# Feed-forward opening: reordered first chunk, a deeper weight look-ahead mode, and an earlier second-norm row update

A Trainium2 kernel in Tile, reviewed for correctness before it was run.

## The reference

~~~python
import jax
import jax.numpy as jnp
from jax import lax
import numpy as np
D_MODEL = 2048
BATCH = 1
SEQ = 256
DEPTH = 1
CHUNK = 64
N_HEADS_M = 4
HEAD_DIM_M = 256
D_M = N_HEADS_M * HEAD_DIM_M
N_HEADS_SB = 8
HEAD_DIM_SB = 128
D_SB = N_HEADS_SB * HEAD_DIM_SB
CONV_W = 4
D_FF = 5632
D_PLE = 256
Q_BLOCK = 128
ALPHA = (2.0 * DEPTH) ** 0.25
BETA = (8.0 * DEPTH) ** -0.25
LN_EPS = 1e-5
NEG_BIG = -1e30
F_BIAS_LO = 3.0
F_BIAS_HI = 6.0
IN_COLS = 4 * D_M + 2 * N_HEADS_M + 3 * D_SB + 2 * D_MODEL
kernel_name = "hybrid_mlstm_stickbreaking_macaron_deepnorm"
def _layer_norm(x, g, b):
    xf = x.astype(jnp.float32)
    mu = jnp.mean(xf, axis=-1, keepdims=True)
    var = jnp.mean(jnp.square(xf - mu), axis=-1, keepdims=True)
    return ((xf - mu) * lax.rsqrt(var + LN_EPS) * g + b).astype(x.dtype)
def _head_norm(h, g):
    mu = jnp.mean(h, axis=-1, keepdims=True)
    var = jnp.mean(jnp.square(h - mu), axis=-1, keepdims=True)
    return (h - mu) * lax.rsqrt(var + LN_EPS) * g
def _swiglu(x, w1, w3, w2):
    return (jax.nn.silu(x @ w1) * (x @ w3)) @ w2
def _causal_conv(x, w):
    s = x.shape[1]
    xp = jnp.pad(x, ((0, 0), (CONV_W - 1, 0), (0, 0)))
    out = xp[:, 0:s] * w[0]
    for j in range(1, CONV_W):
        out = out + xp[:, j:j + s] * w[j]
    return out
def _split_cols(proj):
    sizes = [D_M, D_M, D_M, D_M, N_HEADS_M, N_HEADS_M, D_SB, D_SB, D_SB, D_MODEL, D_MODEL]
    offs = np.cumsum(sizes)[:-1].tolist()
    return jnp.split(proj, offs, axis=-1)
def _heads(t, nh):
    b, s, _ = t.shape
    return t.reshape(b, s, nh, -1).transpose(0, 2, 1, 3).astype(jnp.float32)
def _mlstm_chunkwise(q, k, v, log_i, log_f):
    bsz, nh, s, dh = q.shape
    nc = s // CHUNK
    def to_chunks(t):
        return jnp.moveaxis(t.reshape(bsz, nh, nc, CHUNK, *t.shape[3:]), 2, 0)
    xs = (to_chunks(q), to_chunks(k), to_chunks(v), to_chunks(log_i), to_chunks(log_f))
    causal = jnp.tril(jnp.ones((CHUNK, CHUNK), dtype=bool))
    def step(carry, inp):
        c_prev, n_prev, m_prev = carry
        qc, kc, vc, ic, fc = inp
        b = jnp.cumsum(fc, axis=-1)
        d_log = jnp.where(causal, b[..., :, None] - b[..., None, :] + ic[..., None, :], NEG_BIG)
        inter_log = b + m_prev[..., None]
        m_t = jnp.maximum(jnp.max(d_log, axis=-1), inter_log)
        scores = jnp.einsum('bhtk,bhsk->bhts', qc, kc) * jnp.exp(d_log - m_t[..., None])
        inter_scale = jnp.exp(inter_log - m_t)
        num = (jnp.einsum('bhts,bhsv->bhtv', scores, vc)
               + inter_scale[..., None] * jnp.einsum('bhtk,bhvk->bhtv', qc, c_prev))
        den = jnp.sum(scores, axis=-1) + inter_scale * jnp.einsum('bhtk,bhk->bht', qc, n_prev)
        h = num / jnp.maximum(jnp.abs(den), jnp.exp(-m_t))[..., None]
        g = b[..., -1]
        w_log = g[..., None] - b + ic
        m_new = jnp.maximum(g + m_prev, jnp.max(w_log, axis=-1))
        w = jnp.exp(w_log - m_new[..., None])
        decay = jnp.exp(g + m_prev - m_new)
        c_new = decay[..., None, None] * c_prev + jnp.einsum('bhs,bhsv,bhsk->bhvk', w, vc, kc)
        n_new = decay[..., None] * n_prev + jnp.einsum('bhs,bhsk->bhk', w, kc)
        return (c_new, n_new, m_new), h
    init = (jnp.zeros((bsz, nh, dh, dh), jnp.float32),
            jnp.zeros((bsz, nh, dh), jnp.float32),
            jnp.full((bsz, nh), NEG_BIG, jnp.float32))
    _, h = lax.scan(step, init, xs)
    return jnp.moveaxis(h, 0, 2).reshape(bsz, nh, s, dh)
def _stick_breaking(q, k, v):
    s, dh = q.shape[2], q.shape[3]
    scale = dh ** -0.5
    outs = []
    for t0 in range(0, s, Q_BLOCK):
        end = t0 + Q_BLOCK
        z = jnp.einsum('bhtd,bhsd->bhts', q[:, :, t0:end], k[:, :, :end]) * scale
        tpos = t0 + jnp.arange(Q_BLOCK)
        spos = jnp.arange(end)
        strict = spos[None, :] < tpos[:, None]
        log_one_minus = jnp.where(strict, jax.nn.log_sigmoid(-z), 0.0)
        cum = jnp.cumsum(log_one_minus, axis=-1)
        rem = cum[..., -1:] - cum
        att = jnp.where(strict, jnp.exp(jax.nn.log_sigmoid(z) + rem), 0.0)
        outs.append(jnp.einsum('bhts,bhsd->bhtd', att, v[:, :, :end]))
    return jnp.concatenate(outs, axis=2)
def _hybrid_mixer(x, w_in, b_gates, conv_w, norm_g, w_up_m, w_up_sb, w_out):
    bsz, s, _ = x.shape
    proj = x @ w_in
    mq, mk, mv, mo, mi, mf, sq, sk, sv, ga, gb = _split_cols(proj)
    qk = jax.nn.silu(_causal_conv(jnp.concatenate([mq, mk], axis=-1), conv_w))
    q_m, k_m = jnp.split(qk, 2, axis=-1)
    log_i = (mi + b_gates[:N_HEADS_M]).astype(jnp.float32).transpose(0, 2, 1)
    log_f = jax.nn.log_sigmoid((mf + b_gates[N_HEADS_M:]).astype(jnp.float32)).transpose(0, 2, 1)
    h = _mlstm_chunkwise(_heads(q_m, N_HEADS_M),
                         _heads(k_m, N_HEADS_M) * (HEAD_DIM_M ** -0.5),
                         _heads(mv, N_HEADS_M), log_i, log_f)
    h = _head_norm(h.transpose(0, 2, 1, 3), norm_g.astype(jnp.float32).reshape(N_HEADS_M, HEAD_DIM_M))
    y_m = (h.reshape(bsz, s, D_M) * jax.nn.sigmoid(mo.astype(jnp.float32))).astype(x.dtype)
    y_sb = _stick_breaking(_heads(sq, N_HEADS_SB), _heads(sk, N_HEADS_SB), _heads(sv, N_HEADS_SB))
    y_sb = y_sb.transpose(0, 2, 1, 3).reshape(bsz, s, D_SB).astype(x.dtype)
    merged = jax.nn.sigmoid(ga) * (y_m @ w_up_m) + jax.nn.sigmoid(gb) * (y_sb @ w_up_sb)
    return merged @ w_out
def setup_inputs(seed: int = 0) -> dict:
    key = jax.random.key(seed)
    ks = jax.random.split(key, 24)
    f32 = jnp.float32
    def nrm(k, shape, scale):
        return jax.random.normal(k, shape, f32) * scale
    col_scale = jnp.concatenate([
        jnp.ones((2 * D_M,), f32), jnp.full((D_M,), BETA, f32),
        jnp.ones((D_M + 2 * N_HEADS_M + 2 * D_SB,), f32), jnp.full((D_SB,), BETA, f32),
        jnp.ones((2 * D_MODEL,), f32)])
    f_bias = jnp.linspace(F_BIAS_LO, F_BIAS_HI, N_HEADS_M, dtype=f32)
    b_gates_m = jnp.concatenate([nrm(ks[5], (DEPTH, N_HEADS_M), 0.1),
                                 f_bias[None, :] + nrm(ks[6], (DEPTH, N_HEADS_M), 0.1)], axis=-1)
    return {
        "x": nrm(ks[0], (BATCH, SEQ, D_MODEL), 1.0),
        "p": nrm(ks[1], (DEPTH, BATCH, SEQ, D_PLE), 1.0),
        "ffn1_w1": nrm(ks[2], (DEPTH, D_MODEL, D_FF), D_MODEL ** -0.5),
        "ffn1_w3": nrm(ks[3], (DEPTH, D_MODEL, D_FF), D_MODEL ** -0.5),
        "ffn1_w2": nrm(ks[4], (DEPTH, D_FF, D_MODEL), BETA * D_FF ** -0.5),
        "ln1_g": 1.0 + nrm(ks[7], (DEPTH, D_MODEL), 0.02),
        "ln1_b": nrm(ks[8], (DEPTH, D_MODEL), 0.02),
        "w_in": nrm(ks[9], (DEPTH, D_MODEL, IN_COLS), D_MODEL ** -0.5) * col_scale,
        "b_gates_m": b_gates_m,
        "conv_m": nrm(ks[10], (DEPTH, CONV_W, 2 * D_M), CONV_W ** -0.5),
        "norm_m": 1.0 + nrm(ks[11], (DEPTH, D_M), 0.02),
        "w_up_m": nrm(ks[12], (DEPTH, D_M, D_MODEL), BETA * D_M ** -0.5),
        "w_up_sb": nrm(ks[13], (DEPTH, D_SB, D_MODEL), BETA * D_SB ** -0.5),
        "w_out": nrm(ks[14], (DEPTH, D_MODEL, D_MODEL), BETA * D_MODEL ** -0.5),
        "ln2_g": 1.0 + nrm(ks[15], (DEPTH, D_MODEL), 0.02),
        "ln2_b": nrm(ks[16], (DEPTH, D_MODEL), 0.02),
        "ffn2_w1": nrm(ks[17], (DEPTH, D_MODEL, D_FF), D_MODEL ** -0.5),
        "ffn2_w3": nrm(ks[18], (DEPTH, D_MODEL, D_FF), D_MODEL ** -0.5),
        "ffn2_w2": nrm(ks[19], (DEPTH, D_FF, D_MODEL), BETA * D_FF ** -0.5),
        "ln3_g": 1.0 + nrm(ks[20], (DEPTH, D_MODEL), 0.02),
        "ln3_b": nrm(ks[21], (DEPTH, D_MODEL), 0.02),
        "w_ple_gate": nrm(ks[22], (DEPTH, D_MODEL, D_MODEL), D_MODEL ** -0.5),
        "w_ple_proj": nrm(ks[23], (DEPTH, D_PLE, D_MODEL), D_PLE ** -0.5),
    }
def reference(x, p, ffn1_w1, ffn1_w3, ffn1_w2, ln1_g, ln1_b, w_in, b_gates_m, conv_m, norm_m,
              w_up_m, w_up_sb, w_out, ln2_g, ln2_b, ffn2_w1, ffn2_w3, ffn2_w2, ln3_g, ln3_b,
              w_ple_gate, w_ple_proj):
    for i in range(DEPTH):
        x = _layer_norm(ALPHA * x + 0.5 * _swiglu(x, ffn1_w1[i], ffn1_w3[i], ffn1_w2[i]), ln1_g[i], ln1_b[i])
        mix = _hybrid_mixer(x, w_in[i], b_gates_m[i], conv_m[i], norm_m[i], w_up_m[i], w_up_sb[i], w_out[i])
        x = _layer_norm(ALPHA * x + mix, ln2_g[i], ln2_b[i])
        x = _layer_norm(ALPHA * x + 0.5 * _swiglu(x, ffn2_w1[i], ffn2_w3[i], ffn2_w2[i]), ln3_g[i], ln3_b[i])
        x = x + jax.nn.sigmoid(x @ w_ple_gate[i]) * (p[i] @ w_ple_proj[i])
    return x
_drawn_inputs = setup_inputs
def setup_inputs(seed=0):
    import zlib
    import numpy as np
    out = dict(_drawn_inputs(seed))
    spreads = {}
    factors = {'ln1_g': 3.088,
     'ln1_b': 2.885,
     'norm_m': 8.0,
     'ln2_g': 3.022,
     'ln2_b': 3.196,
     'ln3_g': 3.201,
     'ln3_b': 3.073}
    for name, (base, spread) in spreads.items():
        noise = np.random.default_rng([zlib.crc32(name.encode()), seed]).standard_normal(out[name].shape)
        drawn = base * np.exp(spread * noise) if base else spread * noise
        out[name] = jnp.asarray(drawn.astype(out[name].dtype))
    for name, factor in factors.items():
        out[name] = (out[name] * factor).astype(out[name].dtype)
    return out
~~~

## The kernel before

This version passed the check below.

Parts that the change does not touch are left out, as marked.

~~~python
import heapq
from contextlib import ExitStack
import concourse.bass as bass
import concourse.tile as tile
from concourse import mybir
from concourse._compat import with_exitstack
F32 = mybir.dt.float32
F32R = mybir.dt.float32r
ACT = mybir.ActivationFunctionType
ALU = mybir.AluOpType
P = 128
S = 256
TT = S // P
D = 2048
FF = 5632
HM, DM = 4, 256
HS, DS = 8, 128
PLE = 256
ALPHA = 2.0 ** 0.25
EPS = 1e-5
COL = 512
PAGES = 51
TEMP_BUFS = 6
SEED_AHEAD = 5
HELD = {"ffn": (12, 6), "mix": (6, 6), "woven": (10, 6), "wide": (12, 6)}
RAW_EDGE, SPLIT_EDGE = 4, 11
EDGE = 6
SB_GROUPS = ((8, 9, 2, 3), (10, 11, 4, 5), (12, 13, 6, 7), (14, 15))
AHEAD = 3
PSUM_BUFS = 8
SKEW = 6
HEAD = 2
LAG = 12
TURNED = 30
WARM = 5
WARM2 = 6
TURN_GAP = 3.4
BANK_GAP = 3.0
STICK_GAP = 12.0
GATED_GAP = 16.0
DELAY = {
    "away": 5.0, "sig": 5.0, "form": 10.0, "form_step": 8.0, "ln_turn": 3.6, "ln_step": 2.1, "gb": 14.0, "h": 8.0, "silu": 6.0, "late": 9.0, "last": 5.0, "rest": 0.0, "mt": 3.2,
    "sbt": 4.6, "g0": 3.0, "g1": 4.0, "g2": 12.0, "cv0": 1.0, "cv1": 5.0, "cv2": 1.3,
    "m0": 4.0, "m1": 4.0, "m2": 2.0, "m3": 4.6, "m4": 4.6, "sa": 1.4, "s0": 6.5, "s1a": 4.0, "s1": 4.5, "s2": 3.0, "s3": 5.0, "s4": 5.5,
}
class Sched:
    def __init__(self):
        self.now = 0.0
        self.heap = []
        self.count = 0
        self.slots = []
    def spawn(self, gen, delay=0.0):
        self.count += 1
        heapq.heappush(self.heap, (self.now + delay, self.count, gen))
    def slot(self, delay, gap):
        due = self.now + delay
        for t in sorted(self.slots):
            if abs(t - due) < gap - 1e-9:
                due = t + gap
        self.slots = [t for t in self.slots if t > self.now - gap] + [due]
        return due - self.now
    def spaced(self, gen, delay, gap):
        self.spawn(gen, self.slot(delay, gap))
    def step(self):
        due, _, gen = heapq.heappop(self.heap)
        try:
            delay = next(gen)
        except StopIteration:
            return
        self.count += 1
        heapq.heappush(self.heap, (max(due, self.now) + delay, self.count, gen))
    def run(self):
        while self.heap and self.heap[0][0] <= self.now + 1e-9:
            self.step()
    def until(self, ready):
        while not ready():
            assert self.heap, "nothing left to run"
            self.step()
class ActT:
    def __init__(self, alloc, forms=None, later=False):
        self.alloc, self.soon = alloc, forms is not None and not later
        self.forms, self.whole = forms, {}
        self.tiles = {}
        self.left = {}
    def get(self, c, tt):
        if (c, tt) not in self.tiles:
            self.tiles[c, tt] = self.alloc()
            self.left[c, tt] = 4
        return self.tiles[c, tt]
    def mark(self, c, tt, n):
        self.left[c, tt] -= n
    def ready(self, c, tt):
        return self.left.get((c, tt)) == 0
def columns(name):
    if name != "w_in":
        return None
    sq, gates = 4 * DM * HM + 2 * HM, 4 * DM * HM
    out = [((c, COL),) for c in range(0, gates, COL)] + [((gates, 2 * HM + 2 * DS),)]
    for heads in SB_GROUPS:
        out.append(tuple((sq + h * DS, 2 * DS) for h in heads[::2]))
    return out + [((c, COL),) for c in range(sq + 2 * HS * DS, sq + 3 * HS * DS + 2 * D, COL)]
def laid_out(a, groups):
    import numpy as np
    rows, cols = a.shape
    parts = []
    for ranges in groups or [((c, COL),) for c in range(0, cols, COL)]:
        b = np.concatenate([a[:, c:c + n] for c, n in ranges], axis=1)
        parts.append(b.reshape(rows // (2 * P), 2, P, -1).transpose(0, 2, 1, 3).ravel())
    return np.concatenate(parts)
class Laid:
    def __init__(self, flat, rows, groups, cols=0):
        self.flat, self.at = flat, {}
        at = 0
        for ranges in groups or [((c, COL),) for c in range(0, cols, COL)]:
            n = sum(k for _, k in ranges)
            self.at[ranges] = at, n
            at += rows * n
    def page(self, r, col0, cols):
        at, n = self.at[tuple(col0) if isinstance(col0, list) else ((col0, cols),)]
        assert n == cols and r % (2 * P) == 0
        at += r * n
        return self.flat[at:at + 2 * P * n].rearrange("(p k c) -> p k c", k=2, c=n)
def whole(page):
    return page.rearrange("p k c -> p (k c)")
class Raw:
    def __init__(self, src, cols):
        self.src, self.cols, self.tile, self.early = src, cols, None, False
class Weight:
    def __init__(self, raw, loads, frees, make=None, after=None):
# ... lines 130 to 140 left out
class Mode:
    def __init__(self, name):
        self.name = name
def weave(main, side):
    n = sum(u.cols for u in main if isinstance(u, Unit))
    out, at, seen = [], 0, 0
    for u in main:
        out.append(u)
        if isinstance(u, Unit):
            seen += u.cols
            while at < len(side) and at * n < seen * len(side):
                out.append(side[at])
                at += 1
    return out
def flat(pairs):
    return [u for p in pairs for u in p]
def skewed(pairs):
    return [p[0] for p in pairs] + [p[1] for p in pairs]
@with_exitstack
def kernel_body(
    ctx: ExitStack,
    tc: tile.TileContext,
    x, ffn1_w1, ffn1_w3, ffn1_w2, ln1_g, ln1_b, w_in, b_gates_m,
    w_up_m, w_up_sb, w_out, ln2_g, ln2_b, ffn2_w1, ffn2_w3, ffn2_w2, ln3_g, ln3_b,
    w_ple_gate, w_ple_proj, x_t, p_t, conv_t, gb1, gb2, gb3, out,
):
    nc = tc.nc
# ... lines 168 to 173 left out
    page_pool = ctx.enter_context(tc.tile_pool(name="page", bufs=PAGES))
    consts = ctx.enter_context(tc.tile_pool(name="consts", bufs=1))
    dram_pool = ctx.enter_context(tc.tile_pool(name="dram", bufs=1, space=bass.MemoryType.DRAM))
    temp_pool = ctx.enter_context(tc.tile_pool(name="temp", bufs=TEMP_BUFS))
    small = ctx.enter_context(tc.tile_pool(name="small", bufs=4))
    ps_pool = ctx.enter_context(tc.tile_pool(name="ps", bufs=PSUM_BUFS, space=bass.MemoryType.PSUM))
# ... lines 180 to 182 left out
    def temp():
        sched.until(lambda: temps[0] < TEMP_BUFS)
        temps[0] += 1
        return temp_pool.tile([P, COL], F32, name="temp", tag="temp")
# ... lines 187 to 190 left out
    def misc(shape):
        return ps_pool.tile(shape, F32, name="ms", tag="ps")
    def big(shape=(P, 1024)):
        return page_pool.tile(list(shape), F32, name="big", tag="page")
    def act_tile():
        return page_pool.tile([P, 2, 4, P], F32R, name="actT", tag="page")
# ... lines 197 to 206 left out
    ones = consts.tile([P, P], F32, name="ones")
    nc.vector.memset(ones[:], 1.0)
    ident = consts.tile([P, P], F32, name="ident")
    nc.gpsimd.affine_select(ident[:], ones[:], pattern=[[-1, P]], compare_op=ALU.is_equal,
                            fill=0.0, base=0, channel_multiplier=1)
    eps = consts.tile([P, 1], F32, name="eps")
# ... lines 213 to 228 left out
    away = dram_pool.tile([S, D], F32, name="away")
# ... lines 230 to 238 left out
    tri = consts.tile([P, P], F32R, name="tri")
# ... lines 240 to 245 left out
    bound = consts.tile([P, 1 + P], F32, name="bound")
# ... lines 247 to 290 left out
    def group(w, rows, col0, cols, act, done, seed=None):
        accs = [{} for _ in range(TT)]
        pairs = []
        for i, r in enumerate(rows):
# ... lines 295 to 297 left out
            for u in pairs[-1]:
                u.onto = seed is not None
                u.seed = seed if i == 0 else None
        return pairs
    def seven(wa, ca, wb, cb, rows, cols, act, done, loaded, classical=()):
# ... lines 303 to 305 left out
        def unit(m, i, tile, src, half, sub):
            onto = m in (2, 4)
            u = Unit(tile, half, accs[m], src, i, sub, i == quads[0] and not onto,
                     i == quads[-1] and not (onto and classical), lambda ps, t, m=m: done(m, ps))
            u.onto, u.closes = onto, m not in ((1, 7, 3, 5) if classical else (1, 7))
            return u
        def plus(out, a, b):
# ... lines 313 to 321 left out
        for i in quads:
# ... lines 323 to 325 left out
            if i in loaded[0]:
                m5 = Weight(b11, [], [], plus_load(b11, b12.src), m1)
                m5.by_load = True
                m1.soon.append(m5)
            else:
                m5 = Weight(b11, [b12], [], plus(b11, b11, b12), m1)
            if i in loaded[1]:
                assert i in loaded[0]
                m7 = Weight(b12, [b12], [b12], plus_load(b12, b22.src), m1)
                m7.by_load = b12.early = True
                (m6 if i != quads[0] else m1).soon.append(m7)
            else:
                m7 = Weight(b12, [b12, b22] if i in loaded[0] else [b22], [b12], plus(b12, b12, b22),
                            m1 if i in loaded[0] else m5)
            m6 = Weight(b11, [b22] if i in loaded[1] else [], [], plus(b11, b11, b22), m5)
            m2 = Weight(b21, [b21], [])
            m4 = Weight(b11, [], [b11, b21], plus(b11, b11, b21), m6)
# ... lines 343 to 348 left out
        for i in range(len(quads) + 1):
            then += twos[i:i + 1] + (fours[i - 1:i] if i else [])
        for w, c, banks in ((wa, ca, (2, 4)), (wb, cb, (3, 5))):
            for i in classical:
# ... lines 353 to 403 left out
    program = []
    def mode(name):
        program.append(Mode(name))
    def boundary(name):
        program.append(Boundary())
        mode(name)
    class Norm:
        def __init__(self, g, b, gb, act, wait, away=None):
# ... lines 412 to 415 left out
        def load(self):
            use_table(ACT.Sqrt)
            self.g = [big(), big()]
            self.gb = small.tile([P, 32], F32, name="gbT", tag="gbT", bufs=2)
# ... lines 420 to 423 left out
        def chunk(self, t, c):
            if t not in self.stats:
                self.stats[t] = small.tile([P, 4, 6], F32, name="stats", tag="stats", bufs=2)
# ... lines 427 to 429 left out
        def finish(self, t):
            mv = small.tile([P, 2], F32, name="mv", tag="mv")
            nc.vector.bn_aggr(out=mv[:], in_=self.stats[t][:])
            rstd = small.tile([P, 1], F32, name="rstd", tag="rstd")
# ... lines 434 to 442 left out
        def turn(self, t, c):
# ... lines 444 to 446 left out
            if act.soon:
                if c not in act.whole:
                    act.whole[c] = big()
                whole = act.whole[c][:, t * COL:(t + 1) * COL]
            else:
                whole = temp()[:]
            whole = whole.rearrange("q (k s) -> q k s", s=P)
# ... lines 454 to 480 left out
    def ffn(w1, w3, w2, act, norm, skew=True, ahead=(), before=None):
# ... lines 482 to 489 left out
        def up(c):
            s = {}
            def gate(ps, t):
                s[t] = temp()
                activate(s[t][:], ps, ACT.Silu)
            def hidden(ps, t):
                nc.vector.tensor_tensor(out=s[t][:], in0=ps, in1=s[t][:], op=ALU.mult)
                sched.spaced(turn(s[t], c, t), DELAY["h"] + 2.0 * t, TURN_GAP)
            return group(w1, range(0, D, 2 * P), c * COL, COL, act, gate), group(w3, range(0, D, 2 * P), c * COL, COL, act, hidden)
        def up7(c):
            r, held = {}, {}
            def both(out, a, b, op):
                nc.vector.tensor_tensor(out=out, in0=a, in1=b, op=op)
            def done(m, ps):
                held[m] = ps
                if m == 1:
                    r["u"] = temp()
                    nc.scalar.copy(r["u"][:], ps)
                elif m == 2:
                    r["g0"] = temp()
                    activate(r["g0"][:], ps, ACT.Silu)
                elif m == 6:
                    u, v, z = r["u"], temp(), temp()
                    both(u[:], ps, u[:], ALU.add)
                    both(v[:], held[5], u[:], ALU.add)
                    r["v"], r["z"] = v, z
                    sched.spawn(rest(), DELAY["rest"])
                elif m == 4:
                    activate(r["u"][:], ps, ACT.Silu)
                    sched.spawn(late(r["u"], r["v"], r["z"], r["g0"]), DELAY["late" if c < n - 1 else "last"])
                elif m == 3:
                    sched.until(lambda: "rest" in r)
                    both(r["v"][:], ps, r["v"][:], ALU.subtract)
            def rest():
                both(r["z"][:], held[7], r["v"][:], ALU.add)
                both(held[7], held[7], r["u"][:], ALU.add)
                r["rest"] = True
                return
                yield
            def late(u, v, z, g0):
                both(v[:], v[:], g0[:], ALU.mult)
                nc.vector.scalar_tensor_tensor(out=z[:], in0=z[:], scalar=-1.0, in1=u[:], op0=ALU.mult, op1=ALU.mult)
                drop(2)
                sched.spaced(turn(v, c, 0), DELAY["h"], TURN_GAP)
                sched.spaced(turn(z, c, 1), DELAY["h"] + 2.0, TURN_GAP)
                return
                yield
            return seven(w1, c * COL, w3, c * COL, D, COL, act, done, (range(c == 1, 4), range(1, 4)))
        def up74(c, classical):
            r, held = {}, {}
            def both(out, a, b, op):
                nc.vector.tensor_tensor(out=out, in0=a, in1=b, op=op)
            def done(m, ps):
                held[m] = ps
                if m == 1:
                    r["u"] = temp()
                    nc.scalar.copy(r["u"][:], ps)
                elif m == 6:
                    r["v"] = temp()
                    both(r["u"][:], ps, r["u"][:], ALU.add)
                    both(r["v"][:], held[5], r["u"][:], ALU.add)
                    nc.vector.scalar_tensor_tensor(out=held[5], in0=held[7], scalar=-1.0, in1=r["v"][:],
                                                   op0=ALU.mult, op1=ALU.subtract)
                    both(held[7], held[7], r["u"][:], ALU.add)
                    drop()
                elif m == 3:
                    both(ps, ps, r["v"][:], ALU.subtract)
                    drop()
                elif m in (-2, -4):
                    r[m] = temp()
                    activate(r[m][:], ps, ACT.Silu)
                elif m in (-3, -5):
                    x = r[m + 1]
                    both(x[:], ps, x[:], ALU.mult)
                    sched.spaced(turn(x, c, int(m == -5)), DELAY["h"] + 2.0 * (m == -5), TURN_GAP)
            return seven(w1, c * COL, w3, c * COL, D, COL, act, done, (range(1, 4), range(1, 4)), classical)
        def down(*chunks):
            pairs = []
            for g in range(D // COL):
                def put(ps, t, g=g):
                    if fresh and 0 in chunks:
                        if (t, g // 2) not in res:
                            res[t, g // 2] = big()
                        nc.scalar.copy(xres(t, g * COL), ps)
                    elif fresh and n - 2 in chunks:
                        nc.vector.scalar_tensor_tensor(out=xres(t, g * COL), in0=rows[t, g // 2][:, g % 2 * COL:(g % 2 + 1) * COL],
                                                       scalar=2.0 * ALPHA, in1=ps, op0=ALU.mult, op1=ALU.add)
                    elif n - 1 in chunks:
                        activate(xres(t, g * COL), ps, ACT.Copy, scale=0.5)
                        norm.chunk(t, g)
                    else:
                        nc.scalar.copy(xres(t, g * COL), ps)
                def seed(ps, t, g=g):
                    if 0 in chunks:
                        assert (t, g) in before.whole
                        activate(ps, xres(t, g * COL), ACT.Copy, scale=2.0 * ALPHA)
                    else:
                        nc.scalar.copy(ps, xres(t, g * COL))
                pairs += group(w2, [c * COL + r for c in chunks for r in (0, 2 * P)], g * COL, COL, hT, put,
                               None if fresh and 0 in chunks else seed)
            return pairs
        gate, hidden = up(0)
        program.extend((skewed(gate[:SKEW]) if skew else flat(gate[:SKEW])) + flat(gate[SKEW:]))
        side = in_line([up74(1, (2, 3))] + [up7(c) for c in range(2, n)])
        program.extend(flat(hidden)[:HEAD])
        program.extend(weave(flat(hidden)[HEAD:], side[:24]) + side[24:TURNED])
        main, side = flat(down(0)), side[TURNED:]
        for c in range(1, n - 2, 2):
            at = 56 + (LAG - TURNED) * (c == 1)
            program.extend(weave(main, side[:at]))
            main, side = flat(down(c, c + 1)), side[at:]
        program.extend(weave(main, side))
        if fresh:
            program.append(load_rows)
        program.append(norm.load)
        program.extend(ahead)
        tail = down(9) + down(10)
        program.extend(flat(tail[:-SKEW]) + skewed(tail[-SKEW:]))
        boundary("mix")
    xT = ActT(act_tile, ActT(act_tile))
    def start(c, t):
        dst = xT.get(c, t)
        split_psum(dst[:, 0], dst[:, 1],
                   xT.whole[c][:, t * COL:(t + 1) * COL].rearrange("q (k s) -> q k s", s=P))
        xT.mark(c, t, 4)
        if t == TT - 1:
            sched.spawn(form_turn(xT, c), DELAY["form"] + DELAY["form_step"] * c)
        return
        yield
    x1T = ActT(act_tile, ActT(act_tile), True)
    norm1 = Norm(ln1_g[0], ln1_b[0], gb1, x1T, (24.0, 3.0), put_away)
    ffn(*ffn1, xT, norm1, skew=False, ahead=[lambda: mixer_setup()])
    st = {}
    flags = set()
    def mixer_setup():
        st["sel"] = big()[0:HM, 0:HM * P].rearrange("q (h s) -> q h s", s=P)
        nc.vector.memset(st["sel"], 1.0)
        nc.gpsimd.affine_select(st["sel"], st["sel"], pattern=[[-1, HM], [0, P]], compare_op=ALU.is_equal,
                                fill=0.0, base=0, channel_multiplier=1)
        st["cw"] = small.tile([P, 72], F32, name="cw", bufs=1)
        nc.sync.dma_start(out=st["cw"][:], in_=conv_t)
        st["bi"] = small.tile([HM, 1], F32, name="bi", bufs=1)
        st["bf"] = small.tile([HM, 1], F32, name="bf", bufs=1)
        bg = b_gates_m[0].rearrange("(a h) -> a h", h=HM)
        nc.sync.dma_start(out=st["bi"][:], in_=bg[0].rearrange("(h o) -> h o", o=1))
        nc.sync.dma_start(out=st["bf"][:], in_=bg[1].rearrange("(h o) -> h o", o=1))
    def wait(*names):
        while not all(f in flags for f in names):
            yield 0.6
    sq0 = 2 * DM * HM + 2 * DM * HM + 2 * HM
    def sb_columns(ps, t, heads):
        n = len(heads) * DS
        stage = temp()
        nc.scalar.copy(stage[:, :n], ps[:, :n])
        sched.spaced(sb_turn(t, stage, heads), DELAY["sbt"], BANK_GAP)
    def sv_dest(k, t):
        if ("sv", t) not in st:
            st["sv", t] = big()
        return st["sv", t][:, k * COL:(k + 1) * COL]
    def sv_ready(k, t):
        flags.update(("sv", t, 4 * k + h) for h in range(4))
    def sb_turn(t, stage, heads):
        ps = misc([P, 4, P])
        for k in range(len(heads)):
            nc.tensor.transpose(ps[:, k], stage[:, k * P:(k + 1) * P], ident[:])
        for k in range(0, len(heads), 2):
            name, h = ("sq", "sk")[heads[k] // 8], heads[k] % 8
            if (name, "T", h // 4) not in st:
                st[name, "T", h // 4] = big().rearrange("q (h s) -> q h s", s=S)
            nc.scalar.copy(st[name, "T", h // 4][:, h % 4:h % 4 + 2, t * P:(t + 1) * P], ps[:, k:k + 2])
            flags.update([(name, t, h), (name, t, h + 1)])
        drop()
        return
        yield
    stage_g = {}
    def gates_done(ps, t):
        stage_g[t] = small.tile([P, 2 * HM], F32, name="gst", tag="gst", bufs=2)
        nc.scalar.copy(stage_g[t][:], ps[:, 0:2 * HM])
        sb_columns(ps[:, 2 * HM:], t, (0, 1))
        if t == TT - 1:
            sched.spawn(gates(), DELAY["g0"])
    def gates():
        ps = misc([HM, 2, S])
        for k in range(2):
            for t in range(TT):
                nc.tensor.transpose(ps[:, k, t * P:(t + 1) * P], stage_g[t][:, k * HM:(k + 1) * HM], ident[:])
        rows = big()
        ig, zf, sp, zero = (rows[0:HM, k * S:(k + 1) * S] for k in range(4))
        nc.vector.memset(zero, 0.0)
        nc.vector.tensor_scalar(out=ig, in0=ps[:, 0], scalar1=st["bi"][:, 0:1], scalar2=None, op0=ALU.add)
        nc.vector.tensor_scalar(out=zf, in0=ps[:, 1], scalar1=st["bf"][:, 0:1], scalar2=None, op0=ALU.add)
        yield DELAY["g0"]
        activate(sp, zf, ACT.Abs)
        activate(sp, sp, ACT.Exp, scale=-1.0)
        activate(sp, sp, ACT.Ln, bias=ones[0:HM, 0:1])
        yield DELAY["g1"]
# ... lines 686 to 698 left out
        st["a"] = small.tile([P, TT, HM], F32, name="aT", bufs=1)
        st["em"] = small.tile([P, TT, HM], F32, name="em", bufs=1)
# ... lines 701 to 712 left out
    def conv(which, g, stage):
        for e in range(2):
# ... lines 715 to 720 left out
            if ("qk", h) not in st:
                st["qk", h] = page_pool.tile([P, 2, 2, S], F32, name="qk", tag="page")
# ... lines 723 to 770 left out
    ym_away = dram_pool.tile([2 * TT * P, 2 * 4 * P], F32, name="ymaway")
# ... lines 772 to 778 left out
    def bring_ym_back(units):
# ... lines 780 to 783 left out
        for i in range(0, len(units), 4):
            out += [lambda i=i: one(i // 8, i // 4 % 2)] + units[i:i + 4] if i < 16 else units[i:i + 4]
        return out
    def mlstm(h):
# ... lines 788 to 806 left out
        mv = small.tile([P, TT, 2], F32, name="hmv", tag="hmv")
        r = small.tile([P, TT], F32, name="hr", tag="hr")
        den = small.tile([P, TT], F32, name="den", tag="den", bufs=2)
# ... lines 810 to 812 left out
        for t in range(TT):
# ... lines 814 to 818 left out
            nc.scalar.copy(den[:, t:t + 1], ps[:, DM:])
            yield DELAY["m2"] if t else bank(DELAY["m2"])
        nc.vector.tensor_scalar(out=r[:], in0=den[:], scalar1=-1.0, scalar2=None, op0=ALU.mult)
        nc.vector.tensor_tensor(out=r[:], in0=den[:], in1=r[:], op=ALU.max)
# ... lines 823 to 829 left out
        for t in range(TT):
            stats = small.tile([P, 6], F32, name="hst", tag="hst")
            nc.vector.bn_stats(out=stats[:], in_=hs[:, t])
            nc.vector.bn_aggr(out=mv[:, t], in_=stats[:])
        rstd = small.tile([P, TT, 1], F32, name="hrs", tag="hrs")
# ... lines 835 to 908 left out
        parts = [(ysbT.get(h // 4, t)[:, :, h % 4], ps[:, t * P:(t + 1) * P]) for t in range(TT)]
        for dst, src in parts:
            nc.scalar.copy(dst[:, 0], src)
        for dst, src in parts:
            nc.vector.tensor_tensor(out=dst[:, 1], in0=src, in1=dst[:, 0], op=ALU.subtract)
        for t in range(TT):
            ysbT.mark(h // 4, t, 1)
        drop()
    def in_sequence(gens):
        for g in gens:
            yield from g
    head = group(w_in, range(0, D, 2 * P), 0, COL, x1T, qk_done(0, 0))
    program.extend(skewed(head[:SKEW]) + flat(head[SKEW:]))
    program.extend(flat(group(w_in, range(0, D, 2 * P), 4096, 2 * HM + 2 * DS, x1T, gates_done)))
    for which, g in ((0, 1), (1, 0), (1, 1)):
        program.extend(flat(group(w_in, range(0, D, 2 * P), which * 1024 + g * COL, COL, x1T, qk_done(which, g))))
        if which == 0:
            program.append(lambda: [sched.spawn(forms_later(x1T, c), 4.0 + 12.0 * c) for c in range(4)])
    program.append(lambda: [sched.spawn(in_sequence([mlstm(a), mlstm(a + 1)])) for a in (0, 2)])
    def v(g):
        return flat(group(w_in, range(0, D, 2 * P), 2048 + g * COL, COL, x1T, v_done(g)))
    def sb(*heads):
        col0 = [(sq0 + h * DS, 2 * DS) for h in heads[::2]]
        return flat(group(w_in, range(0, D, 2 * P), col0, len(heads) * DS, x1T,
                          lambda ps, t: sb_columns(ps, t, heads)))
    heads = iter(range(HS))
    def lane():
        for h in heads:
            yield from stick(h)
    mergedT = ActT(act_tile)
    ga0 = sq0 + 3 * HS * DS
    gt = {}
    def gate_done(g, half):
        def done(ps, t):
            if (g, t) not in gt:
                gt[g, t] = big()
            activate(gt[g, t][:, half * COL:(half + 1) * COL], ps, ACT.Sigmoid)
            flags.add(("gate", g, t, half))
        return done
    def merged(g, t):
        return gt[g // 2 * 2, t][:, g % 2 * COL:(g % 2 + 1) * COL]
    def up_done(g, half, last):
        def done(ps, t):
            sched.until(lambda: ("gate", g, t, half) in flags)
            a = gt[g, t][:, half * COL:(half + 1) * COL]
            nc.vector.tensor_tensor(out=a, in0=ps, in1=a, op=ALU.mult)
            if last:
                nc.vector.tensor_tensor(out=merged(g, t), in0=gt[g, t][:, 0:COL], in1=gt[g, t][:, COL:], op=ALU.add)
                if g == 3:
                    sched.spawn(merge_turn(g, t), DELAY["mt"])
        return done
    def merge_turn(g, t):
        transposed(merged(g, t), mergedT, g, t)
        return
        yield
    def branch(g, half):
        return flat(group(w_in, range(0, D, 2 * P), ga0 + half * D + g * COL, COL, x1T, gate_done(g, half)))
    def ups(g, swap=False):
        parts = [flat(group(w_up_m, range(0, HM * DM, 2 * P), g * COL, COL, ymT, up_done(g, 0, swap))),
                 flat(group(w_up_sb, range(0, HS * DS, 2 * P), g * COL, COL, ysbT, up_done(g, 1, not swap)))]
        if swap:
            parts.reverse()
        return parts[0] + parts[1]
    every = (range(4), range(4))
    def gate_dest(g):
        def dest(k, t):
            if (g, t) not in gt:
                gt[g, t] = big()
            return gt[g, t][:, k * COL:(k + 1) * COL]
        return dest
    later = (range(1, 4), range(1, 4))
    def pair(g):
        return both7(w_in, ga0 + g * COL, ga0 + D + g * COL, x1T, gate_dest(g), in_two(lambda t: gt[g, t], lambda k, t: ("gate", g, t, k)), every)
    program.append(lambda: [sched.spawn(lane()) for _ in range(2)])
    program.append(lambda: sched.spawn(in_sequence([gated(h) for h in range(HM)])))
    gate = branch(0, 1)
    main = v(0) + v(1) + sb(*SB_GROUPS[0]) + sb(*SB_GROUPS[1]) + [Mode("wide")] + sb(*SB_GROUPS[2]) + sb(*SB_GROUPS[3]) + [lambda: sched.spawn(lane())] + branch(0, 0) + gate[:4] + bring_ym_back(gate[4:] + ups(0)) + ups(1) + ups(2)
    mode("woven")
    program.extend(weave(main, in_line([both7(w_in, sq0 + 2 * HS * DS, sq0 + 2 * HS * DS + COL, x1T, sv_dest, sv_ready, later),
                                   both7(w_in, 3072, 3072 + COL, x1T, mo_dest, mo_ready, every), pair(1), pair(2), pair(3)])))
    mode("mix")
    program.append(bring_back)
    program.append(lambda: [sched.spawn(merge_turn(g, t), 1.0 + 2.0 * g + t) for g in range(3) for t in range(TT)])
    program.extend(ups(3))
    x2T = ActT(act_tile, ActT(act_tile))
    norm2 = Norm(ln2_g[0], ln2_b[0], gb2, x2T, (46.0, 4.0))
    def out_done(g):
        def done(ps, t):
            assert (t, g) in norm1.whole
            xs = xres(t, g * COL)
            nc.vector.scalar_tensor_tensor(out=xs, in0=xs, scalar=ALPHA, in1=ps, op0=ALU.mult, op1=ALU.add)
            norm2.chunk(t, g)
        return done
    for g in range(4):
        pairs = group(w_out, range(0, D, 2 * P), g * COL, COL, mergedT, out_done(g))
        if g == 3:
            program.extend(flat(pairs[:-SKEW]) + skewed(pairs[-SKEW:]))
        else:
            program.extend(flat(pairs))
        if g == 1:
            program.append(norm2.load)
    boundary("ffn")
    x3T = ActT(act_tile)
    norm3 = Norm(ln3_g[0], ln3_b[0], gb3, x3T, (10.0, 3.0))
    ffn(*ffn2, x2T, norm3, before=norm2)
    pT = ActT(act_tile)
    proj = {}
    def load_p():
        raw = temp()
        nc.sync.dma_start(out=raw[:], in_=p_t)
        for t in range(TT):
            sched.spawn(turn_p(raw.rearrange("q (t k s) -> q t k s", t=TT, s=P), t), 8.0)
    def turn_p(raw, t):
        dst = pT.get(0, t)
        split_psum(dst[:, 0, 0:2], dst[:, 1, 0:2], raw[:, t])
        pT.mark(0, t, 4)
        if t == TT - 1:
            drop()
        return
        yield
    def proj_done(g):
        def done(ps, t):
            if (g // 2, t) not in proj:
                proj[g // 2, t] = big()
            nc.scalar.copy(proj[g // 2, t][:, (g % 2) * COL:(g % 2 + 1) * COL], ps)
        return done
    def ple_done(g, n):
        def done(ps, t):
            sched.until(lambda: (t, g) in norm3.whole)
            ys = [temp()[:, :n] for _ in range(COL // n)]
            for k, y in enumerate(ys):
                activate(y, ps[:, k * n:(k + 1) * n], ACT.Sigmoid)
            for k, y in enumerate(ys):
                c0 = g * COL + k * n
                nc.vector.tensor_tensor(out=y, in0=y, in1=proj[c0 // 1024, t][:, c0 % 1024:c0 % 1024 + n], op=ALU.mult)
                nc.vector.tensor_tensor(out=y, in0=y, in1=xres(t, c0, n), op=ALU.add)
                nc.sync.dma_start(out=out[t * P:(t + 1) * P, c0:c0 + n], in_=y)
                drop()
        return done
    at = len(program) - 24
    program.insert(at, load_p)
    for g in range(4):
        program.extend(flat(group(w_ple_proj, range(0, PLE, 2 * P), g * COL, COL, pT, proj_done(g))))
    for g, n in enumerate((COL, COL, COL, COL // 2)):
        pairs = group(w_ple_gate, range(0, D, 2 * P), g * COL, COL, x3T, ple_done(g, n))
        program.extend(flat(pairs) if n == COL else flat(pairs[:-2]) + skewed(pairs[-2:]))
    def warm(n):
        ps = misc([P, P])
        for _ in range(n):
            nc.tensor.matmul(ps[:], ones[:], ones[:], start=True, stop=True)
    warm(WARM)
    weights, edges, modes = [], [], [(0, "ffn")]
    for u in program:
        if isinstance(u, Boundary):
            edges.append(len(weights))
        elif isinstance(u, Mode):
            modes.append((len(weights), u.name))
        elif isinstance(u, Unit) and u.tile.index is None:
            u.tile.index = len(weights)
            weights.append(u.tile)
    raws = []
    for r in (r for w in weights for r in w.loads):
        raws.insert(len(raws) - (AHEAD if r.early else 0), r)
    splits = {}
    pos = {"load": 0, "split": 0, "at": 0, "raw": 0}
    def at_edge(j):
        return any(-EDGE <= j - e < EDGE for e in edges)
    def limits(j):
        if at_edge(j):
            return RAW_EDGE, SPLIT_EDGE
        return HELD[[m for e, m in modes if e <= j][-1]]
    def pieces(j):
        return [slice(0, 1), slice(1, 2)] if j < 2 else [slice(0, 2)]
    def loads(most=len(raws)):
        while pos["load"] < most and pos["raw"] < (4 if pos["at"] < 6 else limits(pos["split"])[0]):
            j = pos["load"]
            r = raws[j]
            r.tile = page_pool.tile([P, 2, COL], F32, name="raw", tag="page")
# ... lines 1087 to 1101 left out
    def split_one():
# ... lines 1103 to 1107 left out
        splits[j] = [page_pool.tile([P, 2, COL], F32R, name="split", tag="page") for _ in range(2)]
# ... lines 1109 to 1126 left out
    def splits_due():
        most = pos["at"] + 3 if pos["at"] < 8 else len(weights)
        while pos["split"] < most and len(splits) < limits(pos["split"])[1]:
            split_one()
            if at_edge(pos["split"]):
                break
    for c in range(4):
        if c == 0:
            loads(1)
            for t in range(TT):
                load_x(0, range(t, t + 1))
        else:
            load_x(c, range(TT))
        for t in range(TT):
# ... lines 1141 to 1150 left out
    def open_bank(u):
        u.acc["ps"] = ps_pool.tile([P, COL], F32, name="mm", tag="ps")
# ... lines 1153 to 1194 left out
_INS = ["x", "ffn1_w1", "ffn1_w3", "ffn1_w2", "ln1_g", "ln1_b", "w_in", "b_gates_m",
        "w_up_m", "w_up_sb", "w_out", "ln2_g", "ln2_b", "ffn2_w1", "ffn2_w3", "ffn2_w2", "ln3_g", "ln3_b",
        "w_ple_gate", "w_ple_proj"]
_OUTS = [((1, S, D), "float32")]
# ... lines 1199 to 1207 left out
def kernel(**inputs):
# ... lines 1209 to 1213 left out
    for name in _INS:
# ... lines 1215 to 1218 left out
        args.append(nc.dram_tensor(f"in_{name}_dram", a.shape, mybir.dt.from_np(a.dtype), kind="ExternalInput").ap())
    for name, a in columns_first(**inputs).items():
        arrays[f"in_{name}_dram"] = a = np.ascontiguousarray(a)
        args.append(nc.dram_tensor(f"in_{name}_dram", a.shape, mybir.dt.from_np(a.dtype), kind="ExternalInput").ap())
    for i, (shape, dtype) in enumerate(_OUTS):
        dt = mybir.dt.from_np(np.dtype(dtype))
        args.append(nc.dram_tensor(f"out_{i}_dram", shape, dt, kind="ExternalOutput").ap())
# ... lines 1226 to 1230 left out
~~~

## The change

The opening of each feed-forward block is reshaped so that more weights are in flight while the page pool still has room. The first chunk's gate and hidden products run back to back, twelve Strassen units follow, and the first down projection is then woven with the remaining side work. A new mode "early" permits 16 raw pages and 9 split weights until the first down weave ends, when the old "ffn" limits return. The second norm finishes its full rows sooner, because the first down projection now seeds its banks from them earlier.

~~~diff
--- before.py
+++ after.py
@@ -21,18 +21,17 @@
 COL = 512
 PAGES = 51
 TEMP_BUFS = 6
 SEED_AHEAD = 5
-HELD = {"ffn": (12, 6), "mix": (6, 6), "woven": (10, 6), "wide": (12, 6)}
+HELD = {"early": (16, 9), "ffn": (12, 6), "mix": (6, 6), "woven": (10, 6), "wide": (12, 6)}
 RAW_EDGE, SPLIT_EDGE = 4, 11
 EDGE = 6
 SB_GROUPS = ((8, 9, 2, 3), (10, 11, 4, 5), (12, 13, 6, 7), (14, 15))
 AHEAD = 3
 PSUM_BUFS = 8
 SKEW = 6
-HEAD = 2
 LAG = 12
-TURNED = 30
+TURNED = 12
 WARM = 5
 WARM2 = 6
 TURN_GAP = 3.4
 BANK_GAP = 3.0
@@ -587,17 +586,19 @@
                         nc.scalar.copy(ps, xres(t, g * COL))
                 pairs += group(w2, [c * COL + r for c in chunks for r in (0, 2 * P)], g * COL, COL, hT, put,
                                None if fresh and 0 in chunks else seed)
             return pairs
+        mode("early")
         gate, hidden = up(0)
-        program.extend((skewed(gate[:SKEW]) if skew else flat(gate[:SKEW])) + flat(gate[SKEW:]))
+        program.extend((skewed(gate[:SKEW]) if skew else flat(gate[:SKEW])) + flat(gate[SKEW:] + hidden))
         side = in_line([up74(1, (2, 3))] + [up7(c) for c in range(2, n)])
-        program.extend(flat(hidden)[:HEAD])
-        program.extend(weave(flat(hidden)[HEAD:], side[:24]) + side[24:TURNED])
+        program.extend(side[:TURNED])
         main, side = flat(down(0)), side[TURNED:]
         for c in range(1, n - 2, 2):
             at = 56 + (LAG - TURNED) * (c == 1)
             program.extend(weave(main, side[:at]))
+            if c == 1:
+                mode("ffn")
             main, side = flat(down(c, c + 1)), side[at:]
         program.extend(weave(main, side))
         if fresh:
             program.append(load_rows)
@@ -990,9 +991,9 @@
     program.append(bring_back)
     program.append(lambda: [sched.spawn(merge_turn(g, t), 1.0 + 2.0 * g + t) for g in range(3) for t in range(TT)])
     program.extend(ups(3))
     x2T = ActT(act_tile, ActT(act_tile))
-    norm2 = Norm(ln2_g[0], ln2_b[0], gb2, x2T, (46.0, 4.0))
+    norm2 = Norm(ln2_g[0], ln2_b[0], gb2, x2T, (12.0, 3.0))
     def out_done(g):
         def done(ps, t):
             assert (t, g) in norm1.whole
             xs = xres(t, g * COL)
~~~

## The check

The check is the build for the chip, then a run in the instruction-level simulator with its race detector on. The run must end, and the outputs must be finite and agree with the reference within bounds. The ways it can end:

A. it passes
B. a data race: two accesses to the same memory (SBUF, PSUM or DRAM) that nothing orders, a PSUM bank conflict among them
C. a semaphore race: a wait that different increments can meet, or an increment or clear that is not ordered with a wait and can change what the wait sees
D. deadlock or hang: instructions wait on each other for ever, whether the build finds the cycle, the simulator stops, or the run times out
E. NaN or inf turns up in an output or on the way
F. wrong values: finite, but they differ from the reference by more than the check allows
G. a read of memory that was never written or still holds another tile's data, or an access out of bounds
H. the build refuses the kernel: no space, an operand or instruction that the hardware rules do not allow, or a check of the builder such as low-precision accumulation
I. the chip stops the program with an error

## The review, before the run

The arithmetic of each unit is unchanged. The risk lies in emission order and in the 51 slots of tag "page".

**Side accounting.** Before, `side[:30]` preceded the first down weave and `at` was 56+12-30 = 38, so 68 units were consumed. Now 12 precede it and `at` is 56, again 68. Later weaves get the same slices, so no unit is lost or repeated.

**Mode lookup.** `mode("early")` lands on the same index as the initial or boundary "ffn" entry. `limits` takes the last match, so "early" wins. Near a boundary `at_edge` still overrides with (4, 11). Once the split position passes the later `mode("ffn")`, the limits drop to (12, 6).

**Pages at the second block's boundary.**
- The split position reaches e+6 in the t=1 pass of the last `w_out` weights, and raws then jump to 16. Eleven splits (22) + 16 raws + about 3 `mergedT` + 4 residual + 2 gamma = 47.
- The pass then frees splits down to nine. Splits and raws hold 18+16 = 34.
- Adding 4 residual, 2 gamma, 4 `whole` and 4 `x2T` tiles for t=0 gives 48.
- The t=1 tiles take this to 49, 50, 51 and 52. The dangerous one is `x2T(0,1)`: the skewed t=0 pass frees no weight, and the t=1 pass cannot start without it. It fits at 49.
- Only `x2T(3,1)` exceeds the pool, by one. The t=1 matmuls over the first chunks can free a split without it.

**Pages later in the early phase.** Activations and forms hold 16, so with 34 the first block stands at 50. `hT` for chunk 0 makes 52. Residual pages and the next `hT` push emitted demand to about 56–58. The second block likewise reaches about 56 at chunk 0's `hT` and 58 at chunk 1's.

This is the place that deserves the least trust. Up to seven allocations' worth must wait for releases emitted later, meaning about four consumed weights. Nine splits are already allocated ahead, and in the weave most are side units needing neither the new `hT` nor a residual page. The wait looks like a stall, not a cycle.

**PSUM, eight banks.** Before its classical part ends, `up74` keeps banks 1, 7, 3 and 5, and briefly 6. A down group adds two, and seeds or transposes use the rest. The evacuations in `put` do not open later banks. In the first block, `put` may wait for a residual page and hold its bank, but side units keep accumulating in banks already open and free pages.

**Temps.** `temp()` runs the scheduler until fewer than six are live. Removing the hidden/`up74` weave lowers the overlap, and the two gate temps leave through chunk 0's `turn`.

**Norm timing.** `seed` asserts `(t, g) in before.whole`. With (12, 3), the row updates that the first seed reads fall about 24 after `finish`. The first seed comes about 39 units into the block. The old order needed 46 reached in about 57 units, so a unit is at least 0.8 and 39 units are at least 31.

The opposite hazard is updating rows before their transpose reads them. `ln_turn` 3.6 plus 2.1 per chunk puts the last turn near 9.9. `norm3` already uses the tighter (10, 3).

**hT and forms readiness.** `hT` for chunk 0 is turned about 8–10 after hidden ends, and twelve side units now cover this. Forms 0 and 1, needed by the first Strassen quads, are emitted during gate and hidden.

**Loads.** `early` raws move ahead by `AHEAD = 3`, and a limit of 16 leaves more room than 12. Shapes, dtypes, DMA sources and accumulation flags are untouched. Tile derives dependencies from the new order, so no unsynchronised access is added. `HEAD` loses its only visible uses.

Chances: A 71%, B 2%, C 1%, D 17%, E 1%, F 3%, G 2%, H 3%, I 0%.
Forecast: A.

## The result

The version deadlocked.

~~~text
DeadlockException: Deadlock detected!
Tile split_12700 (needed by I-12703, InstTensorTensor from kernel.py::1116) is waiting for a slot of tag 'page' of pool 'page' (bufs=51); all of that tag's slots are held by actT_11891, actT_11922, actT_11971, actT_11990, actT_12008, actT_12032, actT_12057, actT_12082, actT_12174, actT_12177, actT_12264, actT_12267, actT_12357, actT_12360, actT_12453, actT_12471, actT_12474, actT_12494, big_11027, big_11029, big_11031, big_11033, raw_12299, raw_12424, raw_12437, raw_12439, raw_12461, raw_12463, raw_12481, raw_12502, raw_12521, raw_12534, raw_12546, raw_12558, raw_12578, raw_12590, raw_12619, r [cut]
If the tiles on a line above must be live at the same time, raise bufs= for their tag or give some of them another tag.
  line 1227, in kernel: with tile.TileContext(nc) as tc:
~~~

## The repair

A later version passed the same check. Against the failing version:

~~~diff
--- before.py
+++ after.py
@@ -16,19 +16,19 @@
 HM, DM = 4, 256
 HS, DS = 8, 128
 PLE = 256
 ALPHA = 2.0 ** 0.25
 EPS = 1e-5
 COL = 512
 PAGES = 51
 TEMP_BUFS = 6
 SEED_AHEAD = 5
-HELD = {"early": (16, 9), "ffn": (12, 6), "mix": (6, 6), "woven": (10, 6), "wide": (12, 6)}
+HELD = {"early": (12, 8), "ffn": (12, 6), "mix": (6, 6), "woven": (10, 6), "wide": (12, 6)}
 RAW_EDGE, SPLIT_EDGE = 4, 11
 EDGE = 6
 SB_GROUPS = ((8, 9, 2, 3), (10, 11, 4, 5), (12, 13, 6, 7), (14, 15))
 AHEAD = 3
 PSUM_BUFS = 8
 SKEW = 6
 LAG = 12
 TURNED = 12
 WARM = 5
~~~

## Why

**The fault.** `HELD = {"early": (16, 9), ...}` with `mode("early")` admits more weight pages than the 51 slots of tag "page" can hold once a block's long-lived pages are present. `limits(j)` lets `loads` hold 16 raw pages. It lets `splits_due` run nine weights ahead, and `split_one` writes two pages for each: 16 + 18 = 34.

**What the message shows.** The printed holders are 18 `actT`, 4 `big` and 15 `raw`, and the list is cut at "r".
- Eighteen `actT` fits eight activation tiles, eight form tiles and the two `hT` tiles of chunk 0.
- The four `big` tiles are numbered 11027, 11029, 11031 and 11033, well before any listed `actT`. That fits residual rows brought back before the second feed-forward block, so the stop is probably there. This is an inference, because `bring_back`'s body is left out.

These 22 pages leave 29 slots. If the cut part starts with a sixteenth raw, at most 13 slots remain for splits: six pairs and half of a seventh. The mode allows nine pairs. The full demand is 22 + 34 = 56.

**Order of events.** Every printed holder has a lower number than `split_12700`, so by the shared numbering the holders come earlier and the waiter later. Tiles of one tag get their slots in the order in which the code first writes them. Split and `hT` pages that the code writes after the waiter must therefore queue behind it.
- A raw leaves only after the split that reads it, or after later in-place sums such as `m4 = Weight(b11, [], [b11, b21], plus(b11, b11, b21), m6)`. Those that need a new split page stand behind the waiter.
- The activation and form tiles serve units still to come.
- The residual pages are read by `seed` and rewritten by `put`.

`split_12700` waits for any page of the tag, a placed split's included, and many of the printed holders can go only after further weights have been split.

**What is not settled.** Splits already placed should be freed by their matmuls, and the cut message does not show why those matmuls could not go on. One possible link is that banks and `temp` tiles wait for a later `hT` page, which itself queues behind the waiter. Nothing shown confirms it.

**The repair.** One line changes: `"early": (12, 8)`. The same sum becomes 22 + 12 + 16 = 50, one below 51. The old limits (12, 6) gave 46. The look-ahead now fits where it stopped, and the later version passed the whole check, so this removes the excess demand at that point and does not merely silence the message. The margin is one page, and chunk 1's `hT` pages are not in this sum. The passing run, not the sum, shows that later phases work.

By the same sum (16, 8) needs 54 and (12, 9) needs 52. Neither was run, and a sum above 51 does not by itself prove a cycle. Raising `PAGES`, as the message suggests, was not run.

**Not the cause by themselves.** The repaired version keeps `TURNED = 12`, `gate[SKEW:] + hidden`, the absence of `HEAD`, the place where `mode("ffn")` returns, and norm2's `(12.0, 3.0)`. The run does not show whether (16, 9) would have deadlocked in the old order.

## On a chip

As written the kernel never reaches a chip, because the slot deadlock is found at build time. Had such a set of waits been emitted, the engines would wait for ever: the Trainium skill's page "Debugging Trainium Hangs" names an unsatisfiable set of dependencies or semaphore waits as a cause of hangs. No run on a chip is shown.

## The review in hindsight

The review found the right resource and the same sum: "The second block likewise reaches about 56 at chunk 0's `hT`". It called this the place that deserves the least trust, yet judged the wait survivable: "Nine splits are already allocated ahead, and in the weave most are side units needing neither the new `hT` nor a residual page." It concluded "The wait looks like a stall, not a cycle."

The unchecked assumption was that the nine pairs would already own slots and that only `hT` or residual pages would have to wait. The review's own figures contradict it. Its 34 weight pages, 16 activation and form pages and 4 residual pages make 54 in the second block before any `hT` page, so pages other than `hT` and residual ones had to wait. With 22 long-lived pages and 16 raws placed, 13 slots are left, room for six pairs and a half, and a split is then among the waiters. The tool reported a waiting split.

Splits stuck behind a full pool also stop raws from leaving, because a raw is freed through splits and in-place sums. The visible `frees` lists in `seven` and the slot order by first write were enough to see that part of the loop. The review looked at banks and `temp` tiles in sections of their own and argued that side units keep accumulating and free pages. It did not follow one chain from a waiting split through banks and `temp` to another page of the same tag before judging that the excess looked like a stall. It gave D 17% and forecast A.

## What to carry to other kernels

When a look-ahead limit is raised in a pool whose tag is shared by long-lived and streaming tiles, add the long-lived pages to the new limits at the fullest phase and compare the sum with `bufs`. Here the sum at chunk 0 was 56 against 51 and the build deadlocked, and the limits that make the same sum 50 passed. If the sum exceeds `bufs`, find which tile is refused a slot and follow what each holder needs before it can leave; the excess can be a mere stall only where, at each such wait, some holder can leave without the waiting tile or any later tile of that tag.
